# A change to a kernel

A Trainium2 kernel in Tile. Each change is traced through the code before it is run; then its result is given, and at the end why.

## The inputs

From the reference program:

~~~python
D_MODEL = 1024
BATCH = 1
SEQ = 1024
DEPTH = 1
CHUNK = 64
Q_BLOCK = 128
MIX = D_MODEL
W_LRU = MIX // 2
LRU_BLOCKS = 8
LRU_BW = W_LRU // LRU_BLOCKS
LRU_C = 8.0
CONV_A = 4
SB_HEADS = 4
SB_DH = MIX // 4 // SB_HEADS
SB_W = SB_HEADS * SB_DH
DF_HEADS = 4
DF_DV = MIX // 4 // DF_HEADS
DF_DQK = DF_DV // 2
DF_W = DF_HEADS * DF_DV
D_FF = ((8 * D_MODEL // 3 + 255) // 256) * 256
CONV_FF = 3
EPS = 1e-6
IN_SIZES = [W_LRU, W_LRU, SB_W, SB_W, SB_W, DF_W, DF_W, DF_W]
P_IN = sum(IN_SIZES)
kernel_name = 'hybrid_rglru_stickbreak_diffattn_convffn'
_drawn_inputs = setup_inputs
def setup_inputs(seed: int = 0) -> dict:
    key = jax.random.key(seed)
    ks = jax.random.split(key, 24)
    f32 = jnp.float32
    def nrm(k, shape, fan_in):
        return jax.random.normal(k, shape, f32) * (fan_in ** -0.5)
    def gain(k, shape):
        return 1.0 + 0.02 * jax.random.normal(k, shape, f32)
    def small(k, shape):
        return 0.01 * jax.random.normal(k, shape, f32)
    a_c = jax.random.uniform(ks[8], (DEPTH, W_LRU), f32, minval=0.9, maxval=0.999)
    a_base = a_c ** (1.0 / LRU_C)
    return {
        'x': jax.random.normal(ks[0], (BATCH, SEQ, D_MODEL), f32),
        'norm1_g': gain(ks[1], (DEPTH, D_MODEL)),
        'w_in': nrm(ks[2], (DEPTH, D_MODEL, P_IN), D_MODEL),
        'conv_a_w': nrm(ks[3], (DEPTH, CONV_A, W_LRU), CONV_A),
        'conv_a_b': small(ks[4], (DEPTH, W_LRU)),
        'w_rgate': nrm(ks[5], (DEPTH, LRU_BLOCKS, LRU_BW, LRU_BW), LRU_BW),
        'b_rgate': small(ks[6], (DEPTH, W_LRU)),
        'w_igate': nrm(ks[7], (DEPTH, LRU_BLOCKS, LRU_BW, LRU_BW), LRU_BW),
        'b_igate': small(ks[9], (DEPTH, W_LRU)),
        'lru_lambda': jnp.log(a_base) - jnp.log1p(-a_base),
        'lam_q1': 0.1 * jax.random.normal(ks[10], (DEPTH, DF_DQK), f32),
        'lam_k1': 0.1 * jax.random.normal(ks[11], (DEPTH, DF_DQK), f32),
        'lam_q2': 0.1 * jax.random.normal(ks[12], (DEPTH, DF_DQK), f32),
        'lam_k2': 0.1 * jax.random.normal(ks[13], (DEPTH, DF_DQK), f32),
        'subln_g': gain(ks[14], (DEPTH, DF_DV)),
        'w_out': nrm(ks[15], (DEPTH, MIX, D_MODEL), MIX),
        'norm2_g': gain(ks[16], (DEPTH, D_MODEL)),
        'w_ff_up': nrm(ks[17], (DEPTH, D_MODEL, 2 * D_FF), D_MODEL),
        'conv_ff_w': nrm(ks[18], (DEPTH, CONV_FF, 2 * D_FF), CONV_FF),
        'conv_ff_b': small(ks[19], (DEPTH, 2 * D_FF)),
        'w_ff_down': nrm(ks[20], (DEPTH, D_FF, D_MODEL), D_FF),
        'final_g': gain(ks[21], (D_MODEL,)),
    }
def setup_inputs(seed=0):
    import zlib
    import numpy as np
    out = dict(_drawn_inputs(seed))
    spreads = {}
    factors = {'norm1_g': 2.986,
     'b_rgate': 31.432,
     'b_igate': 30.299,
     'lam_q2': 200.0,
     'subln_g': 26.122,
     'norm2_g': 4.36,
     'conv_ff_b': 23.028,
     'final_g': 20.753,
     'conv_a_b': 3.01}
    for name, (base, spread) in spreads.items():
        noise = np.random.default_rng([zlib.crc32(name.encode()), seed]).standard_normal(out[name].shape)
        drawn = base * np.exp(spread * noise) if base else spread * noise
        out[name] = __import__('jax').numpy.asarray(drawn.astype(out[name].dtype))
    for name, factor in factors.items():
        out[name] = (out[name] * factor).astype(out[name].dtype)
    return out
~~~

## The kernel

This version passes the check below. Parts that the changes do not touch are left out, as marked.

~~~python
from contextlib import ExitStack
import concourse.bass as bass
import concourse.tile as tile
from concourse import bass_utils, mybir
from concourse.masks import make_identity
from concourse._compat import with_exitstack
F32 = mybir.dt.float32
F32R = mybir.dt.float32r
I32 = mybir.dt.int32
AF = mybir.ActivationFunctionType
ALU = mybir.AluOpType
PSUM = bass.MemoryType.PSUM
DRAM = bass.MemoryType.DRAM
P = 128
S = 1024
D = 1024
KT = D // P
HALF = 512
EPS = 1e-6
D_FF = 2816
NF = D_FF // P
LRU_C = 8.0
DF_SCALE = 32.0 ** -0.5
SB_SCALE = 64.0 ** -0.5
SLOPES = [2.0 ** (-2.0 * (h + 1)) for h in range(4)]
BIG = 1.0e30
LAM_INIT = 0.8 - 0.6 * 1.0
RSQRT_SEED = 0x5F3759DF
WARM = 14
WARM_T = 4
START = "n0 n1 t0 n2 t1 n3 t2 s1 t3 n4 s2 n5 t4 n6 t5 n7 s3 t6 t7".split()
VECTOR_HI = range(3, 23)
QUOTA = [5.0] * 32 + [4.0] * 16 + [4.8] * 10 + [0.0] * 6
CHORES = (1, 1, 2, 2, 2, 2, 2, 2)
P_COPY = "AAAAAAAA"
REST = (0, 1, 1, 1, 1, 9, 0, 0)
@with_exitstack
def hybrid_trunk(ctx: ExitStack, tc: tile.TileContext, x, norm1_g, w_in, conv_a_w, conv_a_b,
# ... lines 39 to 42 left out
    class Ordered:
        def __init__(self, engine):
            self.engine, self.before = engine, None
        def __getattr__(self, name):
            emit = getattr(self.engine, name)
            def call(*args, **kw):
                ins = emit(*args, **kw)
                if in_order[0]:
                    if self.before is not None:
                        tc.add_manual_dep(ins.ins, self.before.name,
                                          mybir.DependencyInfo(mybir.DependencyClass.NoSync,
                                                               mybir.DependencyReason.DATA),
                                          reason="written order")
                    self.before = ins.ins
                return ins
            return call
    V, A, T = Ordered(nc.vector), Ordered(nc.scalar), Ordered(nc.tensor)
    G = nc.gpsimd
    const = ctx.enter_context(tc.tile_pool(name="const", bufs=1))
    small = ctx.enter_context(tc.tile_pool(name="small", bufs=4))
    big = ctx.enter_context(tc.tile_pool(name="big", bufs=6))
    wst = ctx.enter_context(tc.tile_pool(name="wst", bufs=2))
    dram = ctx.enter_context(tc.tile_pool(name="dram", bufs=1, space=DRAM))
    ps2 = ctx.enter_context(tc.tile_pool(name="ps2", bufs=2, space=PSUM))
    bc = ExitStack()
    ps1 = bc.enter_context(tc.tile_pool(name="ps1", bufs=1, space=PSUM))
    table_use = [None]
    def act(*args, **kw):
        ins = A.activation(*args, **kw)
        if table_use[0] is not None:
            tc.add_manual_dep(ins.ins, table_use[0].name,
                              mybir.DependencyInfo(mybir.DependencyClass.NoSync, mybir.DependencyReason.DATA),
                              reason="table order")
        table_use[0] = ins.ins
    def b16(name, shape=(P, 8, HALF), dt=F32R):
        return big.tile(list(shape), dt, tag="b16", name=name)
    def two_banks(name):
        return ps2.tile([P, S], F32, tag="two", name=name)
    def bank_t(name):
        return ps1.tile([P, HALF], F32, tag="tp", name=name, bufs=3)
# ... lines 83 to 89 left out
    def add_cols(name, w2d, c0, dst=None):
        job_no[name] = len(jobs)
        jobs.append((name, w2d[:, c0:c0 + P].rearrange("(k p) c -> p k c", p=P), True, dst))
    def add_row(name, w2d, k, dst=None):
        job_no[name] = len(jobs)
        jobs.append((name, w2d[k * P:(k + 1) * P, :], False, dst))
    def load_to(n):
        while dma_done[0] < min(n, len(jobs)):
            name, src, cols, _ = jobs[dma_done[0]]
            shape = [P, 8, P] if cols else [P, D]
            if name in direct:
                raw = keep_dst["raw"](name)
            else:
                raw = wst.tile(shape, F32, tag="wraw", name=f"raw_{name}")
            nc.sync.dma_start(raw, src)
            raws[dma_done[0]] = raw
            dma_done[0] += 1
    def split_to(n):
        load_to(n)
        while split_done[0] < min(n, len(jobs)):
# ... lines 110 to 112 left out
            if dst is None:
                hi = wst.tile(shape, F32R, tag="whi", name=f"hi_{name}")
                lo = wst.tile(shape, F32R, tag="wlo", name=f"lo_{name}")
# ... lines 116 to 125 left out
    def weights(name):
        n = job_no[name]
        split_to(n + 1)
        load_to(n + 2)
        return parts.pop(name)
    def ahead(name, more=1):
        n = job_no[name]
        split_to(n + 1 + more)
        load_to(n + 3)
    FT = {}
# ... lines 136 to 143 left out
    def third():
        w = b16("third", (P, 2, 8, P))
        return w[:, 0], w[:, 1]
    for nm in first + later:
        add_cols(nm, w_in[0], FT[nm], third if nm == first[2] else None)
    STREAM = [6, 0, 1, 7, 4]
    KEEP = [2, 5, 3]
# ... lines 151 to 160 left out
    NH = NF // 2
    FO = [f for i in range(NH) for f in (i, i + NH)]
    ident = const.tile([P, P], F32, name="ident")
    make_identity(nc, ident)
    zero = const.tile([P, P], F32, name="zero")
    bones = const.tile([P, 2], F32, name="bones")
    pcol = const.tile([P, 32], F32, name="pcol")
    fcol = const.tile([P, 4 * 44], F32, name="fcol")
    gsub = const.tile([P, 1], F32, name="gsub")
    nlam = const.tile([P, 1], F32, name="nlam")
    spc = const.tile([P, 8], F32, name="spc")
    dfs = const.tile([P, 2], F32, name="dfs")
    eps = const.tile([P, 1], F32, name="eps")
    G.memset(eps, EPS)
    warm = const.tile([P, 1], F32, name="warm")
# ... lines 176 to 188 left out
    def rsqrt_start(xt, junk, scale):
        ss = small.tile([P, 1], F32, tag="ss", name="ss")
        A.activation(junk, xt, AF.Square, accum_out=ss)
        v = small.tile([P, 1], F32, tag="rv", name="rv")
        y = small.tile([P, 1], F32, tag="ry", name="ry")
        A.activation(y, ss, AF.Sqrt, scale=scale, bias=eps)
        V.tensor_scalar(v, ss, scale, EPS, ALU.mult, ALU.add)
        return v, y
    def rsqrt_end(v, y):
        q = small.tile([P, 1], F32, tag="rq", name="rq")
        V.reciprocal(y, y)
        V.scalar_tensor_tensor(q, y, y, v, ALU.mult, ALU.mult)
        V.tensor_scalar(q, q, -0.5, 1.5, ALU.mult, ALU.add)
        V.tensor_tensor(y, y, q, ALU.mult)
        return y
    def rsqrt_bits(ss, n, scale):
        v = small.tile([P, n], F32, tag="bv", name="bv", bufs=2)
        y = small.tile([P, n], F32, tag="by", name="by", bufs=2)
        q = small.tile([P, n], F32, tag="bq", name="bq", bufs=2)
# ... lines 208 to 216 left out
    def transpose_split(xg, hh, hl, t):
        q = (t % 4) * P
        for j in range(2):
            ps = bank_t(f"tp_{t}_{j}").rearrange("p (a b) -> p a b", a=4)
            for k in range(4):
                T.transpose(out=ps[:, k, :], in_=xg[:, (4 * j + k) * P:(4 * j + k + 1) * P], identity=ident)
            h = hh[:, 4 * j:4 * j + 4, q:q + P]
            A.copy(h, ps)
            V.tensor_tensor(hl[:, 4 * j:4 * j + 4, q:q + P], ps, h, ALU.subtract)
# ... lines 226 to 228 left out
    rec = rec_stack.enter_context(tc.tile_pool(name="rec", bufs=1))
    att = att_stack.enter_context(tc.tile_pool(name="att", bufs=1, side="right"))
    def at4(name):
        return att.tile([P, S + 8], F32, tag="at", name=name, bufs=7)
    def lr(name):
        return rec.tile([P, S + 8], F32, tag="lr", name=name, bufs=5)
    def c2(name, dt=F32R):
        return att.tile([P, HALF], dt, tag="c2", name=name, bufs=6)
    wm = ps1.tile([P, P], F32, tag="av", name="warm")
    for _ in range(WARM):
        T.matmul(wm[:, 0:P], lhsT=zero, rhs=zero, start=True, stop=True)
    gb1 = rec.tile([P, S], F32, tag="o", name="gb1", bufs=2)
    xts = []
    for t in range(8):
        if t < 4:
            xt = lr(f"x1_{t}")[:, 0:D]
        else:
            xt = att.tile([P, D], F32, tag="vt", name=f"x1_{t}", bufs=3) if t < 7 else at4(f"x1_{t}")[:, 0:D]
# ... lines 247 to 256 left out
    def mm3(ps, hi, lo, k, h, cs):
        T.matmul(ps, lhsT=hi[:, k, :], rhs=hTh[h][:, k, cs], start=(k == 0), stop=False)
        T.matmul(ps, lhsT=hi[:, k, :], rhs=hTl[h][:, k, cs], start=False, stop=False)
        T.matmul(ps, lhsT=lo[:, k, :], rhs=hTh[h][:, k, cs], start=False, stop=(k == KT - 1))
# ... lines 261 to 309 left out
    def setup_tab():
        tabi = at4("tabi")[:, 0:S].bitcast(I32)
        G.iota(tabi, pattern=[[-1, S]], base=896, channel_multiplier=1)
        V.tensor_copy(tab, tabi)
        V.scalar_tensor_tensor(tab, tab, -1.0, tab, ALU.mult, ALU.max)
        G.memset(tab[0:64, S - 64:S], BIG)
    qk = {}
    def keep_qk(key, scale):
        kind, slot, p = key[0], {"q": 0, "k": 2}[key[1]], int(key[2])
        def consume(h, ps):
            if (kind, p) not in qk:
                qk[kind, p] = b16(f"qk_{kind}{p}", (P, 4, S))
            cs = slice(h * HALF, (h + 1) * HALF)
            hi, lo = qk[kind, p][:, slot, cs], qk[kind, p][:, slot + 1, cs]
            if scale is None:
                A.copy(hi, ps)
                V.tensor_tensor(lo, ps, hi, ALU.subtract)
            else:
                A.activation(hi, ps, AF.Identity, scale=scale)
                V.scalar_tensor_tensor(lo, ps, scale, hi, ALU.mult, ALU.subtract)
        return consume
    vts = {}
    def values(key):
        def consume(h, ps):
            if h == 0:
                vts[key] = att.tile([P, 8, 2, 64], F32, tag="vt", name=f"v_{key}", bufs=3)
            sf = c2(f"vf_{key}_{h}", F32)
            A.copy(sf, ps)
            tp = bank_t(f"vp_{key}_{h}")
            for tb in range(4):
                T.transpose(out=tp[:, tb * P:(tb + 1) * P], in_=sf[:, tb * P:(tb + 1) * P], identity=ident)
            A.copy(vts[key][:, 4 * h:4 * h + 4, :, :], tp.rearrange("p (a b c) -> p a b c", a=4, b=2))
        return consume
# ... lines 343 to 345 left out
    def chore(n=1):
        for _ in range(n):
            if not chores:
                return
            if next(chores[0], "end") == "end":
                chores.pop(0)
# ... lines 352 to 367 left out
    def branch_y(c):
        def consume(h, ps):
            if h == 0:
                lru[c]["ya"] = lr(f"ya_{c}")
            A.copy(lru[c]["ya"][:, h * HALF:(h + 1) * HALF], ps)
            if h == 1:
                (chores if c < 3 else last_scan).append(recur_scan(c))
        return consume
    def recur_gates(c):
# ... lines 377 to 385 left out
        for nm in ("r", "i"):
            raw = st["w" + nm]
            gh = att.tile([P, P], F32R, tag="gw", name=f"gh{nm}_{c}", bufs=4)
            gl = att.tile([P, P], F32R, tag="gw", name=f"gl{nm}_{c}", bufs=4)
# ... lines 390 to 438 left out
    def store_mixed(kt, o, name, heads_apart=False):
        md = dram.tile([2, P, S], F32, name=f"m_{kt}")
# ... lines 441 to 466 left out
    def project(name):
        hi, lo = weights(name)
        for h in range(2):
            ps = bank_t(f"pj_{name}_{h}")
            for k in range(KT):
                mm3(ps, hi, lo, k, h, slice(0, HALF))
                if h == 0 and k == 5:
                    ahead(name)
                if k == KT - 1:
                    consumers[name](h, ps)
                yield
    def start_three(names, between):
        w = [parts.pop(nm) for nm in names]
        ps = [two_banks(f"pj_{nm}") for nm in names[:2]]
        for h in range(2):
            for i, nm in enumerate(names):
                bank = ps[i][:, h * HALF:(h + 1) * HALF] if i < 2 else bank_t(f"pj_{nm}_{h}")
                for k in range(KT):
                    mm3(bank, *w[i], k, h, slice(0, HALF))
                consumers[nm](h, bank)
                for fn in between.get((h, i), ()):
                    fn()
    done = set(first)
    def all_projections():
        for nm in later:
            yield from project(nm)
            done.add(nm)
    filler = all_projections()
    fed = [0]
    def fill_to(n):
        while fed[0] < n:
            fed[0] += 1
            next(filler, None)
    def need(*names):
        while not all(n in done for n in names):
            fed[0] += 1
            if next(filler, "end") == "end":
                return
# ... lines 505 to 522 left out
    def scores(kind, p, i, outs_, rows):
        W = P * (i + 1)
        t = qk[kind, p]
        for c0 in range(0, W, 512):
            n = max(256, min(512, W - c0))
            for m, (a, b) in enumerate(((0, 2), (0, 3), (1, 2))):
                for ps, r in outs_:
                    T.matmul(ps[:, c0:c0 + n], lhsT=t[r:r + rows, a, i * P:(i + 1) * P],
                             rhs=t[r:r + rows, b, c0:c0 + n], start=(m == 0), stop=(m == 2))
    sums = {}
    second = {}
    def part_a(kind, h, i, n):
        W = P * (i + 1)
        p, hh = h // 2, h % 2
        if kind == "d":
            mn = small.tile([P, 2], F32, tag="mn", name=f"mn_{h}_{i}")
            if (h % 2, i) == (0, 0):
                sums[h // 2] = small.tile([P, 16], F32, tag="s1", name=f"s1_{h // 2}", bufs=2)
            s1 = sums[h // 2][:, 8 * (h % 2) + i:8 * (h % 2) + i + 1]
            s2 = small.tile([P, 1], F32, tag="s2", name=f"s2_{h}_{i}")
            es = []
            pss = [two_banks(f"sd_{h}_{i}_{sub}") for sub in range(2)]
            scores(kind, p, i, [(ps, 64 * hh + 32 * sub) for sub, ps in enumerate(pss)], 32)
            for sub, ps in enumerate(pss):
                e = at4(f"e_{h}_{i}_{sub}")
                V.tensor_tensor_reduce(e[:, 0:W], ps[:, 0:W], tab[:, S - W:S], SLOPES[h], 3.0 * BIG,
# ... lines 549 to 571 left out
        held[n] = (gam, bet)
        yield
    def part_b(kind, h, i, held):
        W = P * (i + 1)
# ... lines 576 to 586 left out
    def weighted(ptiles, vt, hh, j, put, name, nh):
        av = ps1.tile([P, P], F32, tag="av", name=f"av_{name}")
        held = []
        def gather(c, pt):
            for b in (2, 3, 0, 1):
                kb, qi = 1 - b // 2, b % 2
                if c == j and b == 0:
                    continue
                T.matmul(av[64 * qi:64 * qi + 64, :], lhsT=vt[:, 2 * c + kb, hh, :], rhs=pt[:, b * P:(b + 1) * P],
                         start=(c == 0 and kb == 0), stop=(c == j and kb == qi))
# ... lines 597 to 617 left out
    def put_split(o, hh, j):
        def put(av):
            A.copy(o[:, 512 * hh + P * j:512 * hh + P * j + P], av)
        return put
    def put_plain(o, hh, j):
        def put(av):
            for qi in range(2):
                c0 = P * (2 * j + qi)
                (V.tensor_copy if (hh, j) == (1, 2) else A.copy)(o[64 * hh:64 * hh + 64, c0:c0 + P], av[64 * qi:64 * qi + 64, :])
        return put
    def sub_norm(p, o):
# ... lines 629 to 638 left out
        m2 = small.tile([P, 16], F32, tag="m2", name=f"m2_{p}", bufs=2)
# ... lines 640 to 659 left out
    tiles = [("d", h, i) for h in range(4) for i in range(8)]
# ... lines 661 to 665 left out
    def load_mixed():
        for g in range(4):
            mixed[g] = b16(f"mx{g}", (P, 8, 2, 256))
        for g in range(4):
            for kt in STREAM + KEEP[:-2]:
                if kt in mix_dram:
                    load_mixed_tile(g, kt)
                elif g == 0:
                    late.append(kt)
    def load_mixed_tile(g, kt):
        cs = slice(g * 256, (g + 1) * 256)
        nc.sync.dma_start(mixed[g][:, kt].bitcast(F32), mix_dram[kt][:, :, cs].rearrange("a p s -> p a s"))
# ... lines 678 to 692 left out
    held = {}
# ... lines 694 to 696 left out
    def drain(gen):
        for _ in gen:
            pass
    def tile_a(n):
        if n >= len(tiles):
            return
        kind, h, i = tiles[n]
        yield from part_a(kind, h, i, n)
    quota = 0.0
    drain(tile_a(0))
    for n, (kind, h, i) in enumerate(tiles):
# ... lines 708 to 738 left out
        for at, pc_ in enumerate(sched):
# ... lines 740 to 746 left out
        if i % 2 == 1:
# ... lines 748 to 751 left out
            if outs[kind, p] is None:
                outs[kind, p] = rec.tile([P, S], F32, tag="o", name=f"o_{kind}{p}", bufs=2)
# ... lines 754 to 767 left out
    ff = ctx.enter_context(tc.tile_pool(name="ff", bufs=1, side="right"))
    def x4(name, shape=(P, 8, P), dt=F32R):
        return ff.tile(list(shape), dt, tag="x4", name=name, bufs=6)
    def sc(name, shape=(P, 8, P), dt=F32):
        return ff.tile(list(shape), dt, tag="sc", name=name, bufs=2)
    def cv_t(name):
        return ff.tile([P, S], F32, tag="cv", name=name, bufs=2)
    def w2_t(i, name, shape=(P, D), dt=F32):
        return ff.tile(list(shape), dt, tag=f"w2{i}", name=name)
    def snap(tag, name, n=HALF):
        return ff.tile([P, n], F32, tag=tag, name=name)
# ... lines 779 to 784 left out
    def load_ff():
        nc.sync.dma_start(gb2, norm2_g.broadcast_to([P, D]))
        nc.sync.dma_start(frows[0], cfw[0:88])
        nc.sync.dma_start(frows[1][0:44], cfw[88:132])
        nc.sync.dma_start(frows[1][44:88], cfb)
    def setup_ff():
        for j in range(2):
            pf = bank_t(f"pf{j}")
            T.transpose(out=pf[:, 0:88], in_=frows[j], identity=ident[0:88, 0:88])
            V.tensor_copy(fcol[:, 88 * j:88 * j + 88], pf[:, 0:88])
    x2_dram = dram.tile([4, P, D], F32, name="x2_dram")
    qdram = [dram.tile([7, 2, P, HALF], F32, name=f"qd_{i}") for i in range((NH + 1) // 2)]
    hns = {}
    B = {}
    started = {}
    def norm2_add(t, ps):
        V.tensor_tensor(acc[t], acc[t], ps, ALU.add)
        ss = small.tile([P, 1], F32, tag="ss", name="ss")
        y = small.tile([P, 1], F32, tag="ry", name="ry")
        A.activation(ps, acc[t], AF.Square, accum_out=ss)
        A.activation(y, ss, AF.Sqrt, scale=1.0 / D, bias=eps)
        started[t] = (ss, y)
    def norm2_r(t):
        ss, y = started[t]
        v = small.tile([P, 1], F32, tag="rv", name="rv")
        V.tensor_scalar(v, ss, 1.0 / D, EPS, ALU.mult, ALU.add)
        started[t] = rsqrt_end(v, y)
    def norm2_x(t):
        hns[t] = cv_t(f"xg2_{t}")
        V.scalar_tensor_tensor(hns[t], acc[t], started.pop(t), gb2, ALU.mult, ALU.mult)
    def norm2_a(t, ps):
        V.tensor_tensor(acc[t], acc[t], ps, ALU.add)
        started[t] = rsqrt_start(acc[t], ps, 1.0 / D)
    def norm2_b(t):
        r = rsqrt_end(*started.pop(t))
        xg = cv_t(f"xg2_{t}")
        V.scalar_tensor_tensor(xg, acc[t], r, gb2, ALU.mult, ALU.mult)
        hns[t] = xg
        if t < 4:
            nc.sync.dma_start(x2_dram[t], acc[t])
    def norm2(t, ps):
        norm2_a(t, ps)
        norm2_b(t)
    def quarter(name):
        return b16(name, (P, 2, 4, HALF))
    def norm2_t(t):
        if t == 0:
            B["h"], B["l"] = b16("h2h"), b16("h2l")
        transpose_split(hns.pop(t), B["h"], B["l"], t)
    def banks_of(t):
        xg = hns.pop(t)
        res = []
        for j in range(2):
            ps = bank_t(f"tp_{t}_{j}").rearrange("p (a b) -> p a b", a=4)
            for k in range(4):
                T.transpose(out=ps[:, k, :], in_=xg[:, (4 * j + k) * P:(4 * j + k + 1) * P], identity=ident)
            res.append(ps)
        return res
    t12, t3f = {}, {}
    def sub(o, a, b):
        V.tensor_tensor(o, a, b, ALU.subtract)
    def tq(t):
        return slice((t % 4) * P, (t % 4 + 1) * P)
    def halves4(tile_):
        return tile_[:, 0], tile_[:, 1]
    def t12_tiles(t):
        if t == 4:
            B["T1"], B["22"], B["T2"] = quarter("T1"), quarter("B22"), quarter("T2")
            B["T4"] = fin.tile([P, 2, 4, HALF], F32R, tag="acc03", name="T4")
        if t == 5:
            t12[t] = (t12[4][0], snap("sb", "t2f_5").rearrange("p (a b) -> p a b", a=4))
        else:
            t12[t] = halves4(x4(f"t12_{t}", (P, 2, 4, P), F32) if t == 7 else sc(f"t12_{t}", (P, 2, 4, P)))
        if t % 2 == 0:
            t3f[t], t3f[t + 1] = halves4(sc(f"t3f_{t}", (P, 2, 4, P)) if t == 4
                                         else x4(f"t3f_{t}", (P, 2, 4, P), F32))
    def t3_b22(t, c22):
        q, b22 = tq(t), B["22"]
        sub(t3f[t], c22, t3f[t])
        sub(b22[:, 1, :, q], c22, b22[:, 0, :, q])
    def last_tokens(t):
        t12_tiles(t)
        q = tq(t)
        t1f, t2f = t12[t]
        b22, t1, t2 = B["22"], B["T1"], B["T2"]
        ps0, ps1 = banks_of(t)
        sub(t1f, ps0, B["h"][:, 0:4, q])
        A.copy(t3f[t], ps0)
        sub(t1f, t1f, B["l"][:, 0:4, q])
        A.copy(b22[:, 0, :, q], ps1)
        sub(t2f, ps1, t1f)
        A.copy(t1[:, 0, :, q], t1f)
        A.copy(t2[:, 0, :, q], t2f)
        t3_b22(t, ps1)
        sub(t1[:, 1, :, q], t1f, t1[:, 0, :, q])
        sub(t2[:, 1, :, q], t2f, t2[:, 0, :, q])
    c22s = {}
    def last_t1(t):
        t12_tiles(t)
        q, t1 = tq(t), B["T1"]
        ps0, ps1 = banks_of(t)
        if t == 6:
            c22s[6], c22s[7] = halves4(x4("c22", (P, 2, 4, P), F32))
        sub(t12[t][0], ps0, B["h"][:, 0:4, q])
        sub(t12[t][0], t12[t][0], B["l"][:, 0:4, q])
        A.copy(t1[:, 0, :, q], t12[t][0])
        A.copy(t3f[t], ps0)
        A.copy(c22s[t], ps1)
    def last_t1_low(t):
        sub(B["T1"][:, 1, :, tq(t)], t12[t][0], B["T1"][:, 0, :, tq(t)])
    def last_t2(ts_):
        for t in ts_:
            sub(t12[t][1], c22s[t], t12[t][0])
            A.copy(B["T2"][:, 0, :, tq(t)], t12[t][1])
        for t in ts_:
            sub(B["T2"][:, 1, :, tq(t)], t12[t][1], B["T2"][:, 0, :, tq(t)])
    def last_b22(t):
        A.copy(B["22"][:, 0, :, tq(t)], c22s[t])
        t3_b22(t, c22s[t])
    def t3_parts(t):
        if t == 4:
            B["T3"] = quarter("T3")
        q, t3 = tq(t), B["T3"]
        A.copy(t3[:, 0, :, q], t3f[t])
        sub(t3[:, 1, :, q], t3f[t], t3[:, 0, :, q])
    def t4_sum(t, eng):
        q, f = tq(t), t12[t][1]
        eng.tensor_tensor(f, f, B["h"][:, 4:8, q], ALU.subtract)
        eng.tensor_tensor(f, f, B["l"][:, 4:8, q], ALU.subtract)
    def t4_parts(t, eng):
        q, t4, f = tq(t), B["T4"], t12[t][1]
        A.copy(t4[:, 0, :, q], f)
        eng.tensor_tensor(t4[:, 1, :, q], f, t4[:, 0, :, q], ALU.subtract)
    rg, rv, wx, wy, wz, ww = {}, {}, {}, {}, {}, {}
    def load_cols(n, which, tile_):
        c0 = (FO[n] + (NF if which == "v" else 0)) * P
        nc.sync.dma_start(tile_, w_ff_up[0, :, c0:c0 + P].rearrange("(k p) c -> p k c", p=P))
        (rv if which == "v" else rg)[n] = tile_
    def raw_t(name):
        return wst.tile([P, 8, P], F32, tag="wraw", name=name)
    def load_pair(n):
        if n < NF:
            load_cols(n, "g", raw_t(f"rg_{n}"))
            load_cols(n, "v", sc(f"rv_{n}"))
    def split(hi, lo, raw):
        A.copy(hi, raw)
        sub(lo, raw, hi)
    def prep_x(n, part="hl"):
        if "h" in part:
            if n < 2:
                hi = wst.tile([P, 8, P], F32R, tag="whi", name=f"xh_{n}")
                lo = wst.tile([P, 8, P], F32R, tag="wlo", name=f"xl_{n}")
            else:
                hi, lo = x4(f"xh_{n}"), x4(f"xl_{n}")
            wx[n] = (hi, lo)
            A.copy(hi, rg[n])
        if "l" in part:
            sub(wx[n][1], rg[n], wx[n][0])
    def prep_w(n, part="hl"):
        if "h" in part:
            w = w2_t((n + 1) % 2, f"w_{n}", (P, 2, 4, P), F32R)
            ww[n] = (w[:, 0], w[:, 1])
            A.copy(w[:, 0], rv[n][:, 4:8])
        if "l" in part:
            sub(ww[n][1], rv[n][:, 4:8], ww[n][0])
    def prep_s(n, part="yz"):
        g, v = rg[n], rv[n]
        if "y" in part:
            V.tensor_tensor(v[:, 4:8], v[:, 0:4], v[:, 4:8], ALU.add)
            sub(v[:, 0:4], g[:, 0:4], v[:, 0:4])
        if "z" in part:
            sub(g[:, 0:4], v[:, 4:8], g[:, 0:4])
            sub(g[:, 4:8], g[:, 4:8], g[:, 0:4])
    def prep_yz(name, n):
        hi, lo = x4(f"{name}h_{n}"), x4(f"{name}l_{n}")
        one, two = (rv[n][:, 4:8], rg[n][:, 0:4]) if name == "y" else (rv[n][:, 0:4], rg[n][:, 4:8])
        A.copy(hi[:, 0:4], one)
        A.copy(hi[:, 4:8], two)
        sub(lo[:, 0:4], one, hi[:, 0:4])
        sub(lo[:, 4:8], two, hi[:, 4:8])
        (wy if name == "y" else wz)[n] = (hi, lo)
    def product(ps, w, k0, b, begin, skip=False, ks=range(4)):
        hi, lo = w
        bh, bl = b
        for k in ks:
            T.matmul(ps, lhsT=hi[:, k0 + k, :], rhs=bh(k), start=(begin and k == 0), stop=False,
                     skip_group_check=skip)
            T.matmul(ps, lhsT=hi[:, k0 + k, :], rhs=bl(k), start=False, stop=False, skip_group_check=skip)
            T.matmul(ps, lhsT=lo[:, k0 + k, :], rhs=bh(k), start=False, stop=(k == 3), skip_group_check=skip)
    def b_(name):
        if name in ("11", "21"):
            k0 = 0 if name == "11" else 4
            return (lambda k: B["h"][:, k0 + k, :]), (lambda k: B["l"][:, k0 + k, :])
        return (lambda k: B[name][:, 0, k, :]), (lambda k: B[name][:, 1, k, :])
    H0, H1 = slice(0, HALF), slice(HALF, S)
    ad, be, p1, u2, cg, cvl, ga, va = {}, {}, {}, {}, {}, {}, {}, {}
    def prod1(n, ks=range(4)):
        if n not in ad:
            ad[n] = two_banks(f"ad_{n}")
        product(ad[n][:, H0], wx[n], 0, b_("11"), True, ks=ks)
    def copy1(n):
        A.copy(ad[n][:, H1], ad[n][:, H0])
    def prod2(n):
        product(ad[n][:, H1], wx.pop(n), 4, b_("21"), False, True)
    def c11(n):
        cg[n] = wst.tile([P, S], F32, tag="whi", name=f"cg_{n}")
        A.copy(cg[n][:, H0], ad.pop(n)[:, H1])
    def tap0(name, c, f):
        cv = cv_t(name)
        A.activation(cv, c, AF.Identity, bias=ffb(f), scale=ffw(2, f))
        return cv
    def taps(cv, c, f):
        for k in (1, 0):
            d = 2 - k
            V.scalar_tensor_tensor(cv[:, d:], c[:, 0:S - d], ffw(k, f), cv[:, d:], ALU.mult, ALU.add)
    def gate_tap0(n):
        if n >= 0:
            ga[n] = tap0(f"ga_{n}", cg[n], FO[n])
    def gate_taps(n):
        if n >= 0:
            taps(ga[n], cg.pop(n), FO[n])
    def val_taps(n):
        if n >= 0:
            taps(va[n], cvl.pop(n), NF + FO[n])
    def silu(n):
        if n >= 0:
            A.activation(ga[n], ga[n], AF.Silu)
    gt = {}
    QN = ("11", "S1", "S2", "S4", "S3", "12", "22")
    def quart(name, i, n=1):
        if n == 1:
            return qdram[i // 2][QN.index(name), i % 2]
        return qdram[i // 2][QN.index(name)].rearrange("f p s -> p f s")
    def s3_sum(i):
        if i >= 0:
            g0 = gt[2 * i]
            sub(g0[:, H1], g0[:, H0], g0[:, H1])
            nc.sync.dma_start(quart("S3", i), g0[:, H1])
    def s_sums(i):
        if i >= 0:
            g0, g1 = gt.pop(2 * i), gt.pop(2 * i + 1)
            sub(g1[:, H1], g1[:, H1], g0[:, H1])
            nc.sync.dma_start(quart("S2", i), g1[:, H1])
            V.tensor_tensor(g0[:, H0], g0[:, H0], g1[:, H1], ALU.add)
            nc.sync.dma_start(quart("S1", i), g0[:, H0])
            sub(g1[:, H0], g1[:, H0], g1[:, H1])
            nc.sync.dma_start(quart("S4", i), g1[:, H0])
    def gated(n):
        if n >= 0:
            i = n // 2
            g = wst.tile([P, S], F32, tag="wlo" if n % 2 else "whi", name=f"g_{n}")
            V.tensor_tensor(g, va.pop(n), ga.pop(n), ALU.mult)
            gt[n] = g
            if n % 2 == 0:
                nc.sync.dma_start(quart("11", i), g[:, H0])
            else:
                nc.sync.dma_start(quart("12", i), g[:, H0])
                nc.sync.dma_start(quart("22", i), g[:, H1])
    def bank_s(i, name):
        return psd.tile([P, HALF], F32, tag=f"s{(i + 3) % 4}", name=name, bufs=1)
    u3, pb, pe = {}, {}, {}
    def prod5(n):
        pb[n] = bank_s(2 * n, f"b_{n}")
        product(pb[n], wy[n], 0, b_("T1"), True)
    def prod6(n):
        product(ad[n][:, H0], wy.pop(n), 4, b_("T2"), False, True)
    def prod4(n):
        pe[n] = bank_s(2 * n + 1, f"e_{n}")
        product(pe[n], ww.pop(n), 0, b_("T4"), True)
    def prod7(n):
        product(ad[n][:, H0], wz[n], 0, b_("T3"), False, True)
    def prod3(n):
        product(pb[n], wz[n], 4, b_("22"), False, True)
        if n < NF - 1:
            wz.pop(n)
    def copy2(n):
        u2[n] = snap("sb", f"u2_{n}")
        A.copy(u2[n], ad[n][:, H0])
    def copy3(n):
        u3[n] = snap("sa", f"u3_{n}")
        A.copy(u3[n], ad[n][:, H0])
    def c22_c21(n, beside=lambda: None, behind=lambda: None):
        cvl[n] = wst.tile([P, S], F32, tag="wlo", name=f"cv_{n}")
        va[n] = cv_t(f"va_{n}")
        V.tensor_tensor(cvl[n][:, H1], u3[n], u5 if n == NF - 1 else pb[n], ALU.add)
        beside()
        V.tensor_tensor(cvl[n][:, H0], u3.pop(n), pe.pop(n), ALU.subtract)
        for h in (H1, H0):
            A.activation(va[n][:, h], cvl[n][:, h], AF.Identity, bias=ffb(NF + FO[n]), scale=ffw(2, NF + FO[n]))
        behind()
    def c12(n):
        V.tensor_tensor(cg[n][:, H1], u2.pop(n), pb[n], ALU.add)
    u5 = None
    def frame(n, nxt):
        nonlocal u5
        if n >= 2:
            prod1(n)
        c11(n - 1)
        if n > 0:
            c22_c21(n - 1, lambda: prep_w(n + 1, "h") if 0 < n < NF - 1 else None,
                    lambda: prep_w(n + 1, "l") if 0 < n < NF - 1 else None)
            if n % 2 == 0:
                s3_sum(n // 2 - 1)
            val_taps(n - 1)
        if n >= 2:
            copy1(n)
        if n == 1:
            prod5(n)
        if n > 0:
            prod3(n - 1)
            c12(n - 1)
            prep_yz("z", n)
        load_pair(n + 2)
        if n > 0:
            gate_tap0(n - 1)
        if n >= 2:
            prod2(n)
        nxt(0)
        if n > 0:
            gate_taps(n - 1)
        if n != 1:
            prod5(n)
        nxt(1)
        if n % 2 == 1:
            s_sums((n - 3) // 2)
        if n == NF - 1:
            u5 = x4("u5", (P, HALF), F32)
            A.copy(u5, pb[n])
        prod6(n)
        copy2(n)
        if n > 0:
            silu(n - 1)
        nxt(2)
        if n == NF - 1:
            prod3(n)
        prod4(n)
        if n > 0:
            gated(n - 1)
        nxt(3)
        prod7(n)
        copy3(n)
    def operands(n):
        def step(i):
            if i == 0:
                if n >= 2:
                    prep_x(n, "h")
                if n < 2:
                    prep_w(n, "h")
            elif i == 1:
                if n >= 2:
                    prep_x(n, "l")
                if n < 2:
                    prep_w(n, "l")
                prep_s(n)
            else:
                prep_yz("y", n)
        return step
    def out_mm(ps, t, kt, hi, lo, begin, end):
        m = mixed[t // 2][:, kt]
        tsl = slice((t % 2) * P, (t % 2 + 1) * P)
        for n in range(2):
            ns = slice(n * HALF, (n + 1) * HALF)
            T.matmul(ps[:, ns], lhsT=m[:, 0, tsl], rhs=hi[:, ns], start=begin, stop=False)
            T.matmul(ps[:, ns], lhsT=m[:, 0, tsl], rhs=lo[:, ns], start=False, stop=False)
            T.matmul(ps[:, ns], lhsT=m[:, 1, tsl], rhs=hi[:, ns], start=False, stop=end)
    NS = len(STREAM)
    for grp in range(4):
        toks = (2 * grp, 2 * grp + 1)
        pss = {t: two_banks(f"oc_{t}") for t in toks}
        for ki, kt in enumerate(STREAM + (KEEP if grp == 0 else [])):
            nm = f"wo{grp}_{kt}"
            hi, lo = weights(nm)
            ahead(nm)
            if kt in KEEP:
                kept[kt] = (hi, lo)
            for t in toks:
                out_mm(pss[t], t, kt, hi, lo, ki == 0, ki == 7)
            if grp == 0:
                chore(REST[ki])
                if ki == 7:
                    rec_stack.close()
                    fin = ctx.enter_context(tc.tile_pool(name="fin", bufs=1))
                    acc03 = fin.tile([P, 4, D], F32, tag="acc03", name="acc03")
                    acc += [acc03[:, t, :] for t in range(4)]
                    acc += [fin.tile([P, D], F32, name=f"acc_{t}") for t in range(4, 8)]
            if ki == (7 if grp == 0 else 1):
                for t in toks:
                    nc.sync.dma_start(acc[t], x[0, t * P:(t + 1) * P, :])
                if grp == 0:
                    load_ff()
            if ki == 2 and grp == 1:
                setup_ff()
            if ki == 3 and grp in (1, 2):
                for t in (2 * grp - 2, 2 * grp - 1):
                    norm2_t(t)
            if grp == 3:
                if ki == 1:
                    in_order[0] = True
                    load_cols(1, "g", w2_t(1, "rg_1a"))
                if ki == 2:
                    load_cols(0, "g", raw_t("rg_0"))
                    load_cols(0, "v", raw_t("rv_0"))
                    ahead(f"wo3_{STREAM[3]}", 0)
                    last_tokens(4)
                if ki == 3:
                    ahead(f"wo3_{STREAM[4]}", 0)
                    t4_sum(4, V)
                    last_tokens(5)
                if ki == 4:
                    t4_parts(4, V)
                    prep_x(1)
                    prep_x(0)
                    t4_sum(5, V)
                    t4_parts(5, V)
        if grp == 0:
            for t in toks:
                norm2(t, pss[t])
            continue
        for t in toks:
            for i, kt in enumerate(KEEP):
                out_mm(pss[t], t, kt, *kept[kt], False, i == len(KEEP) - 1)
            if grp == 3 and t == 6:
                prep_w(0)
                norm2_add(t, pss[t])
                prep_s(0, "y")
                norm2_r(t)
            elif grp == 3:
                norm2_add(t, pss[t])
            else:
                norm2(t, pss[t])
    norm2_x(6)
    prod1(0)
    prep_s(0, "z")
    norm2_r(7)
    norm2_x(7)
    copy1(0)
    last_t1(6)
    prod1(1)
    last_t1_low(6)
    prep_yz("y", 0)
    prod2(0)
    copy1(1)
    last_t1(7)
    last_t1_low(7)
    load_pair(1)
    load_pair(2)
    bc.close()
    psd = ctx.enter_context(tc.tile_pool(name="psd", bufs=1, space=PSUM))
    for i in range(4):
        psd.tile([P, HALF], F32, tag=f"s{i}", name=f"s{i}", bufs=1)
    prod5(0)
    last_t2((6, 7))
    prod6(0)
    copy2(0)
    for t in (6, 7):
        t4_sum(t, V)
    for t in (6, 7):
        t4_parts(t, V)
    prod4(0)
    for t in (6, 7):
        last_b22(t)
    prep_yz("z", 0)
    for t in range(4, 8):
        t3_parts(t)
    prod2(1)
    prep_w(1)
    prep_s(1)
    prod7(0)
    copy3(0)
    prep_yz("y", 1)
    for n in range(1, NF - 1):
        frame(n, operands(n + 1))
    dw = {}
    PRODS = (("11", "a"), ("S1", "b"), ("S2", "b"), ("S4", "c"), ("S3", "a"), ("12", "d"), ("22", "d"))
    STEPS = [(k, j) for k in range(7) for j in range(6)]
    def dw_at(which, j):
        f = 2 * j + (0 if which in "ab" else 12)
        if f // 4 not in dw:
            dw[f // 4] = b16(f"dw_{f // 4}", (P, 4, D), F32)
        cols = H0 if which in "ad" else H1
        return dw[f // 4][:, f % 4:f % 4 + (1 if j == 5 else 2), cols]
    def load_b(which, j):
        r0 = (2 * j + (0 if which in "ab" else NH)) * P
        n = 1 if j == 5 else 2
        nc.sync.dma_start(dw_at(which, j), w_ff_down[0, r0:r0 + n * P, H0 if which in "ad" else H1]
                          .rearrange("(f p) s -> p f s", p=P))
    LOAD_B = [("a", j) for j in range(6)] + [("b", j) for j in range(6)] + [("c", j) for j in range(6)]
    LOAD_B += [("d", j) for j in range(6)]
    b_done = [0]
    a_done = [0]
    araw = {}
    A_TAGS = ["wraw", "wraw"]
    def load_b_to(n):
        while b_done[0] < min(n, len(LOAD_B)):
            load_b(*LOAD_B[b_done[0]])
            b_done[0] += 1
    def load_a_to(n):
        while a_done[0] < min(n, len(STEPS)):
            s_ = a_done[0]
            k, j = STEPS[s_]
            tag = A_TAGS[s_] if s_ < len(A_TAGS) else ("wlo", "whi")[s_ % 2]
            if j == 5:
                araw[s_] = wst.tile([P, 1, HALF], F32, tag=tag, name=f"ar_{s_}")
                nc.sync.dma_start(araw[s_][:, 0], quart(PRODS[k][0], 2 * j))
            else:
                sh = (P, 2, HALF)
                araw[s_] = w2_t(1, "ar_3", sh) if s_ == 3 else wst.tile(list(sh), F32, tag=tag, name=f"ar_{s_}")
                nc.sync.dma_start(araw[s_], quart(PRODS[k][0], 2 * j, 2))
            a_done[0] += 1
    aops, bops = {}, {}
    def b_tiles(s_):
        sh = (P, 2, HALF)
        if s_ == 0:
            return sc("bh_0", sh, F32R), w2_t(1, "bl_0", sh, F32R)
        if s_ == 1:
            return sc("bh_1", sh, F32R), w2_t(0, "bl_1", sh, F32R)
        turn = (s_ - s_ // 6 - 2) % 3
        if turn == 1:
            return sc(f"bh_{s_}", sh, F32R), sc(f"bl_{s_}", sh, F32R)
        pool, tag = (wst, "wraw") if turn == 0 else (ff, "cv")
        return tuple(pool.tile(list(sh), F32R, tag=tag, name=f"b{c}_{s_}", bufs=2) for c in "hl")
    def prep(s_, part="ab"):
        if s_ >= len(STEPS):
            return
        k, j = STEPS[s_]
        which = PRODS[k][1]
        if "b" in part:
            q = dw_at(which, j)
            if k == 1:
                sub(q, q, dw_at("a", j))
            elif k == 2:
                sub(q, dw_at("c", j), q)
            elif k == 4:
                sub(q, dw_at("b", j), q)
        if "a" in part:
            load_a_to(s_ + 1)
            raw = araw.pop(s_)
            if j == 5:
                both = w2_t(1, f"a_{s_}", (P, 2, HALF), F32R)
                hi, lo = both[:, 0:1], both[:, 1:2]
            else:
                hi, lo = x4(f"ah_{s_}", (P, 2, HALF)), x4(f"al_{s_}", (P, 2, HALF))
            split(hi, lo, raw)
            aops[s_] = (hi, lo)
        if "b" in part:
            raw = dw_at(which, j)
            if j == 5:
                hi, lo = (ff.tile([P, 1, HALF], F32R, tag=tag, name=f"b_{s_}{tag}") for tag in ("sa", "sb"))
            else:
                hi, lo = b_tiles(s_)
            split(hi, lo, raw)
            if k == 5:
                sub(raw, dw_at("b", j), raw)
            bops[s_] = (hi, lo)
    pu = {}
    pv = []
    def bank_of(k, t):
        if k in (1, 3, 5):
            if not pv:
                pv.extend((two_banks("v_0"), two_banks("v_1")))
            return pv[t // 2][:, (t % 2) * HALF:(t % 2 + 1) * HALF]
        if t not in pu:
            pu[t] = psd.tile([P, HALF], F32, tag=f"s{(3, 0, 1, 2)[t]}", name=f"u_{t}", bufs=1)
        return pu[t]
    def down_mm(s_, t):
        k, j = STEPS[s_]
        (ah, al), (bh, bl) = aops[s_], bops[s_]
        ts_ = slice(t * P, (t + 1) * P)
        ps = bank_of(k, t)
        fresh = k in (0, 1, 5, 6)
        nf = 1 if j == 5 else 2
        for q in range(nf):
            end = j == 5 and q == nf - 1
            T.matmul(ps, lhsT=ah[:, q, ts_], rhs=bh[:, q, :], start=(fresh and j == 0 and q == 0), stop=False,
                     skip_group_check=not fresh)
            T.matmul(ps, lhsT=ah[:, q, ts_], rhs=bl[:, q, :], start=False, stop=False, skip_group_check=not fresh)
            T.matmul(ps, lhsT=al[:, q, ts_], rhs=bh[:, q, :], start=False, stop=end, skip_group_check=not fresh)
    def step_mm(s_):
        for t in range(4):
            down_mm(s_, t)
    def add_to(t, cs, ps, op=ALU.add):
        V.tensor_tensor(acc[t][:, cs], acc[t][:, cs], ps, op)
    GOES = ([(0, H0)], [(4, H1)], [(0, H1)], [(0, H1)], [(4, H0), (4, H1)], [(0, H0)])
    todo = []
    def flush(k):
        for t in range(4):
            for t0, cs in GOES[k]:
                todo.append(lambda t=t, t0=t0, cs=cs: add_to(t0 + t, cs, bank_of(k, t)))
            if k in (3, 4):
                todo.append(lambda t=t: right_half(GOES[k][0][0] + t))
            if k == 5:
                todo.append(lambda t=t: left_a(t))
                if t > 0:
                    todo.append(lambda t=t: left_b(t - 1))
        if k == 5:
            todo.append(lambda: left_b(3))
    def o_view(t):
        i = 12 + 2 * t if t < 4 else 2 * (t - 4)
        return dw[i // 4][:, i % 4:i % 4 + 2, H1 if t < 4 else H0]
    ssr, left = {}, {}
    def right_half(t):
        ssr[t] = small.tile([P, 1], F32, tag="sr", name=f"sr_{t}", bufs=8)
        o = o_view(t)[:, 1]
        A.activation(o, acc[t][:, H1], AF.Square, accum_out=ssr[t])
        V.tensor_scalar(ssr[t], ssr[t], 1.0 / D, EPS, ALU.mult, ALU.add)
        V.tensor_tensor(o, acc[t][:, H1], gfin[:, H1], ALU.mult)
    def left_a(t):
        sl = small.tile([P, 1], F32, tag="sl", name=f"sl_{t}")
        v = small.tile([P, 1], F32, tag="rv", name="rv")
        y = small.tile([P, 1], F32, tag="ry", name="ry")
        A.activation(o_view(t)[:, 0], acc[t][:, H0], AF.Square, accum_out=sl)
        A.activation(y, sl, AF.Sqrt, scale=1.0 / D, bias=ssr[t])
        left[t] = (sl, v, y)
    def left_b(t):
        o = o_view(t)
        sl, v, y = left.pop(t)
        V.tensor_scalar(v, sl, 1.0 / D, ssr[t], ALU.mult, ALU.add)
        r = rsqrt_end(v, y)
        A.activation(o[:, 1], o[:, 1], AF.Identity, scale=r)
        V.scalar_tensor_tensor(o[:, 0], acc[t][:, H0], r, gfin[:, H0], ALU.mult, ALU.mult)
        nc.sync.dma_start(out[0, t * P:(t + 1) * P, H1], o[:, 1])
        nc.sync.dma_start(out[0, t * P:(t + 1) * P, H0], o[:, 0])
    def final_left(t):
        add_to(t, H0, bank_of(6, t - 4), ALU.subtract)
        left_a(t)
        left_b(t)
    last = NF - 1
    def start_down(i):
        if i == 0:
            load_a_to(1)
            load_b_to(1)
            load_a_to(2)
            load_b_to(4)
        elif i == 2:
            prep(0, "a")
        elif i == 3:
            prep(0, "b")
            prep(1, "a")
    frame(last, start_down)
    acc03 = fin.tile([P, 4, D], F32, tag="acc03", name="acc03b")
    for t in range(4):
        acc[t] = acc03[:, t, :]
    load_a_to(3)
    load_b_to(6)
    c11(last)
    c22_c21(last)
    c12(last)
    prep(1, "b")
    step_mm(0)
    gate_tap0(last)
    prep(2)
    val_taps(last)
    step_mm(1)
    gate_taps(last)
    for t in range(4):
        nc.sync.dma_start(acc[t], x2_dram[t])
    prep(3)
    silu(last)
# ... lines 1443 to 1468 left out
_INS = ['x', 'norm1_g', 'w_in', 'conv_a_w', 'conv_a_b', 'w_rgate', 'b_rgate', 'w_igate', 'b_igate',
        'lru_lambda', 'lam_q1', 'lam_k1', 'lam_q2', 'lam_k2', 'subln_g', 'w_out', 'norm2_g',
        'w_ff_up', 'conv_ff_w', 'conv_ff_b', 'w_ff_down', 'final_g']
_OUTS = [((1, 1024, 1024), 'float32')]
def kernel(**inputs):
# ... lines 1474 to 1480 left out
    for name in _INS:
        a = _np.ascontiguousarray(inputs[name])
        arrays[f"in_{name}_dram"] = a
        args.append(nc.dram_tensor(f"in_{name}_dram", a.shape, _mybir.dt.from_np(a.dtype), kind="ExternalInput").ap())
    for i, (shape, dtype) in enumerate(_OUTS):
        dt = _mybir.dt.from_np(_np.dtype(dtype))
        args.append(nc.dram_tensor(f"out_{i}_dram", shape, dt, kind="ExternalOutput").ap())
# ... lines 1488 to 1492 left out
~~~

## The check

Each version is built for the chip and then run in the instruction-level simulator with its race detector on. The run must end, and the outputs must be finite and agree with the reference within bounds. A version can fail by a data race, a semaphore race, a deadlock, NaN or inf, wrong values, a read of memory that it has not written, or a refusal by the build. The simulator fills memory that was never written with NaN and refuses most reads of bytes that still belong to an earlier tile. Tile gives a tile its slot at its first write; tiles of one tag take their slots in the order in which the code first writes them, while other ready work may be reordered; a deadlock over slots is found when the kernel is built.

## Change 1, to the kernel above

~~~diff
--- before.py
+++ after.py
@@ -1194,8 +1194,6 @@
                     t4_parts(4, V)
                     prep_x(1)
                     prep_x(0)
-                    t4_sum(5, V)
-                    t4_parts(5, V)
         if grp == 0:
             for t in toks:
                 norm2(t, pss[t])
@@ -1204,8 +1202,8 @@
             for i, kt in enumerate(KEEP):
                 out_mm(pss[t], t, kt, *kept[kt], False, i == len(KEEP) - 1)
             if grp == 3 and t == 6:
+                norm2_add(t, pss[t])
                 prep_w(0)
-                norm2_add(t, pss[t])
                 prep_s(0, "y")
                 norm2_r(t)
             elif grp == 3:
@@ -1214,13 +1212,13 @@
                 norm2(t, pss[t])
     norm2_x(6)
     prod1(0)
-    prep_s(0, "z")
     norm2_r(7)
     norm2_x(7)
     copy1(0)
     last_t1(6)
     prod1(1)
     last_t1_low(6)
+    prep_s(0, "z")
     prep_yz("y", 0)
     prod2(0)
     copy1(1)
@@ -1234,12 +1232,12 @@
         psd.tile([P, HALF], F32, tag=f"s{i}", name=f"s{i}", bufs=1)
     prod5(0)
     last_t2((6, 7))
+    for t in (5, 6, 7):
+        t4_sum(t, V)
+    for t in (5, 6, 7):
+        t4_parts(t, V)
     prod6(0)
     copy2(0)
-    for t in (6, 7):
-        t4_sum(t, V)
-    for t in (6, 7):
-        t4_parts(t, V)
     prod4(0)
     for t in (6, 7):
         last_b22(t)
~~~

### Trace

1. The diff, hunk by hunk.
 - Group 3, ki 4: `t4_sum(5, V)` and `t4_parts(5, V)` go. They touch `t12[5][1]` (tag `sb`), `B["h"]`, `B["l"]` and T4 (tag `acc03`).
 - Group 3, t == 6: `norm2_add(6)` now precedes `prep_w(0)`, which writes tag `w21` from `rv[0][:, 4:8]`.
 - `prep_s(0, "z")` moves from after `prod1(0)` to after `last_t1_low(6)`; it writes `rg[0]`.
 - After `last_t2((6, 7))`: the T4 sum and parts loops now cover 5, 6, 7 and precede `prod6(0)` and `copy2(0)`.

2. Is `t12[5][1]` still alive at the late `t4_sum(5)`? `t12_tiles(5)` gives `snap("sb", "t2f_5")`, and pool `ff` has bufs=1. The next printed `sb` tile is `u2_0`, in `copy2(0)`. The changed order is t4_sum 5,6,7, then t4_parts 5,6,7, then `prod6(0)`, then `copy2(0)`. The last read of t2f_5 is the subtract in `t4_parts(5)`, written before the first write of u2_0. The old loop position, after `copy2(0)`, would have put u2_0 ahead of a needed reader; the loops moved with it, so no slot cycle forms.

3. Do the contents of t2f_5 survive? `last_tokens(5)` writes them and copies them to T2. Between there and the sum come `last_t1(6)`, `last_t1(7)` and `last_t2((6, 7))`, which use `t12[6]` and `t12[7]` only. `t12[6]` is a `sc` tile and `t12[7]` an `x4` tile. The `sc` tile t12_6 needs the slot of t12_4: its accesses end with `last_tokens(5)` (half 0) and `t4_parts(4)` (half 1), both untouched. Token 5's sum never reads t12_4.

4. What of the other operands? `t4_sum(5)` reads `B["h"][:, 4:8, 128:256]` and the same of `B["l"]`. These are written by `norm2_t(1)` only; `last_tokens` and `last_t1` merely read `B["h"]` and `B["l"]`. The frames keep reading them through `b_("11")` and `b_("21")`, so both stay allocated. All operands are SBUF, which VectorE may read.

5. T4 coverage. First write is `t4_parts(4)` at ki 4, unchanged, so `acc03` changes hands at the same point, after the `x2_dram` stores. Columns: token 4 at 0:128, 5 at 128:256, 6 at 256:384, 7 at 384:512. `prod4(0)` is the first reader, k 0 to 3, both halves, and all four tokens are written before it. Nothing reads T4 during `prod5(0)` or `prod6(0)`: those take T1 and T2.

6. Tokens 6 and 7: `last_t2` writes `t12[t][1]` and both T2 halves before `t4_sum(t)` alters the source. `last_b22` follows and uses `c22s` and `t3f`, never `t12[t][1]`. `prod6(0)` reads B["T2"], which is complete. For token 5, T2's high and low parts were taken in `last_tokens(5)`, before the sum.

7. Could written order cause a cycle? The wrappers chain V, A and T. V's sums need earlier V results; A's T4 copies need those sums; V's low parts need the A copies. T runs `prod5(0)` then `prod6(0)`, neither needing T4; A's `copy2(0)` needs `prod6(0)`. Each arrow points backwards in the written order, so it closes.

8. `prep_w(0)` after `norm2_add(6)`: it reads `rv[0][:, 4:8]`, and `prep_s(0, "y")` overwrites that half. The order is norm2_add, prep_w, prep_s y: still raw weights. Its `w21` slot comes from rg_1a, last read by `prep_x(1)` at ki 4. `norm2_add(6)` touches `acc[6]`, `pss[6]`, and tags ss and ry, whose order of first writes is unchanged, and it releases a two-bank slot for ad_0.

9. `prep_s(0, "z")`: computes `g[:, 0:4] = v[:, 4:8] - g[:, 0:4]`, then `g[:, 4:8] -= g[:, 0:4]`. `prod1(0)` and `prod2(0)` read the separate `wx[0]` tiles from `prep_x(0)`. The first reader of changed g is `prep_yz("y", 0)`, immediately behind the new position. The y part ran earlier, so v holds its sums.

10. Slots elsewhere. `x4` writes: t3f_6, c22, yh_0, yl_0, t12_7, zh_0 make six, then zl_0. Before zl_0, `t4_parts(7)` ends t12_7 and `prod6(0)` ends y, as written ahead of `prep_yz("z", 0)`. `load_pair(1)` waits for `wraw` until rg_0 or rv_0 ends at that same z step; no needed load stands behind it. PSUM tags keep their order.

11. Lines 779 to 784 are left out; no first write printed there moves. The riskiest access is the late read of t2f_5 against u2_0 in the single `sb` slot; the loop `for t in (5, 6, 7)` standing before `copy2(0)` closes it. Values are the same arithmetic on the same data. The forecast is that the version passes.

Verdict before the run: it passes the check (chance of passing: 95 in 100).

### Result

The version passed the check.

## Why change 1 passed

A near version deadlocked:

~~~text
DeadlockException: Deadlock detected!
Tile rg_1_5194 (needed by I-5195, InstDMACopy from kernel.py::921) is waiting for a slot of tag 'wraw' of pool 'wst' (bufs=2); all of that tag's slots are held by rg_0_4948, rv_0_4950.
Tile acc03b_8421 (needed by I-8506, InstDMACopy from kernel.py::1438) is waiting for a slot of tag 'acc03' of pool 'fin' (bufs=1); all of that tag's slots are held by T4_4955.
Tile w_0_5060 (needed by I-5061, InstTensorCopy from kernel.py::49) is waiting for a slot of tag 'w21' of pool 'ff' (bufs=1); all of that tag's slots are held by rg_1a_4928.
If the tiles on a line above must be live at the same time, raise bufs= for their tag or give some of them another tag.
[cut]
~~~

From that version to this one:

~~~diff
--- before.py
+++ after.py
@@ -1192,6 +1192,7 @@
                     last_tokens(5)
                 if ki == 4:
+                    t4_parts(4, V)
+                    prep_x(1)
                     prep_x(0)
-                    t4_parts(4, V)
         if grp == 0:
             for t in toks:
@@ -1212,5 +1213,4 @@
     norm2_x(6)
     prod1(0)
-    prep_x(1)
     norm2_r(7)
     norm2_x(7)
~~~

The easiest break is a single-slot tag. Tag `w21` of pool `ff` has bufs=1 and holds `rg_1a` until `prep_x(1)` copies and subtracts it. `prep_w(0)` then takes the slot for `w_0`. This version moves `prep_w(0)` behind `norm2_add(t, pss[t])`, but `prep_x(1)` stays at ki 4, ahead of both, so the last reader of `rg_1a` precedes the next tile's first write.

The near version put `prep_x(1)` after `prod1(0)`, behind `prep_w(0)`. The wrappers chain VectorE and ScalarE work in written order, so `prep_x(1)` waits behind the `w_0` copy, which waits for the slot only `prep_x(1)` can free. The message names that pair: `w_0_5060` waits for `w21`, held by `rg_1a_4928`. Its `wraw` and `acc03` lines are likely consequences, since `rg_0`, `rv_0` and `T4` have readers further behind. The rule comes from the code and the message.

The same rule covers tag `sb`: `t4_sum(5, V)` and `t4_parts(5, V)` now come late, yet their loops stand before `copy2(0)`, which first writes `u2_0` over the slot of `t2f_5`. A version with those loops after `copy2(0)` was not run.

On a chip. No chip run of this version is shown, and a pass in the simulator leaves that open.

The trace in hindsight. The forecast was right. No false step found here. Steps 2 and 8 decided it: step 2 places the last reads of `t2f_5` before `u2_0`, and step 8 says `w21` "comes from rg_1a, last read by `prep_x(1)` at ki 4", the very pair the near version's message names. Step 11 ranked `sb` as the riskiest access, while the deadlock shown is on `w21`; both are one-slot hand-overs. Recounting step 10 gives six `x4` tiles through `zh_0`, with `t12_7`, `yh_0` and `yl_0` finished before `zl_0`. The build settles that no slot cycle exists, including the doubt step 11 left about the unprinted lines. No step rested on a guess.

To carry over. When a change moves a reader or writer of a tag with bufs=1 in an engine-ordered kernel, check that the old tile's last reader is still written before the next tile's first write.
